# A change to a kernel

A Trainium2 kernel in Tile. Each change is traced through the code before it is run; then its result is given, and at the end why.

## The inputs

From the reference program:

~~~python
D_MODEL = 1024
BATCH = 1
SEQ = 256
DEPTH = 2
HEAD_DIM = 64
N_HEADS_A = 8
N_KV_A = 2
HPG_A = N_HEADS_A // N_KV_A
N_HEADS_B = 8
N_HEADS = N_HEADS_A + N_HEADS_B
WIDTH_A = N_HEADS_A * HEAD_DIM
WIDTH_B = N_HEADS_B * HEAD_DIM
MIX_WIDTH = WIDTH_A + WIDTH_B
KV_A = N_KV_A * HEAD_DIM
IN_SPLITS = (WIDTH_A, KV_A, KV_A, KV_A, KV_A, KV_A, KV_A, N_HEADS_A * 3, WIDTH_B, WIDTH_B, WIDTH_B)
IN_WIDTH = sum(IN_SPLITS)
CMP_LEN = 32
CMP_STRIDE = 16
CMP_HIDDEN = 256
SEL_BLOCK = 64
SEL_TOPK = 16
WIN_A = 512
NSA_QBLOCK = 64
DIL_PAIRS = ((128, 1), (512, 4), (2048, 16))
N_BUCKETS = 32
MAX_DISTANCE = 2048
D_FF = 2816
N_EXPERTS = 8
TOP_K = 2
D_FF_EXPERT = 3584
MOE_CHUNK = 256
RMS_EPS = 1e-6
NEG = -1e30
SCALE = HEAD_DIM ** -0.5
kernel_name = 'hymba_nsa_dilated_moe_trunk'
_drawn_inputs = setup_inputs
def setup_inputs(seed: int = 0) -> dict:
    key = jax.random.key(seed)
    k = jax.random.split(key, 24)
    n_dense = (DEPTH + 1) // 2
    n_moe = DEPTH // 2
    def nrm(kk, shape, scale):
        return jax.random.normal(kk, shape, jnp.float32) * scale
    def gain(kk, shape):
        return 1.0 + 0.02 * jax.random.normal(kk, shape, jnp.float32)
    return {
        'x': nrm(k[0], (BATCH, SEQ, D_MODEL), 1.0),
        'rel_bias': nrm(k[1], (N_BUCKETS, N_HEADS), 0.5),
        'attn_norm': gain(k[2], (DEPTH, D_MODEL)),
        'w_in': nrm(k[3], (DEPTH, D_MODEL, IN_WIDTH), D_MODEL ** -0.5),
        'nsa_q_norm': gain(k[4], (DEPTH, HEAD_DIM)),
        'nsa_k_norm': gain(k[5], (DEPTH, 3, HEAD_DIM)),
        'cmp_pos': nrm(k[6], (DEPTH, 2, CMP_LEN, HEAD_DIM), 0.1),
        'cmp_w1': nrm(k[7], (DEPTH, 2, CMP_LEN * HEAD_DIM, CMP_HIDDEN), (CMP_LEN * HEAD_DIM) ** -0.5),
        'cmp_b1': nrm(k[8], (DEPTH, 2, CMP_HIDDEN), 0.01),
        'cmp_w2': nrm(k[9], (DEPTH, 2, CMP_HIDDEN, HEAD_DIM), CMP_HIDDEN ** -0.5),
        'dil_q_norm': gain(k[10], (DEPTH, HEAD_DIM)),
        'dil_k_norm': gain(k[11], (DEPTH, HEAD_DIM)),
        'out_norm': gain(k[12], (DEPTH, MIX_WIDTH)),
        'w_out': nrm(k[13], (DEPTH, MIX_WIDTH, D_MODEL), MIX_WIDTH ** -0.5),
        'ffn_norm': gain(k[14], (DEPTH, D_MODEL)),
        'ffn_w_gate': nrm(k[15], (n_dense, D_MODEL, D_FF), D_MODEL ** -0.5),
        'ffn_w_up': nrm(k[16], (n_dense, D_MODEL, D_FF), D_MODEL ** -0.5),
        'ffn_w_down': nrm(k[17], (n_dense, D_FF, D_MODEL), D_FF ** -0.5),
        'router_w': nrm(k[18], (n_moe, D_MODEL, N_EXPERTS), D_MODEL ** -0.5),
        'exp_w_gate': nrm(k[19], (n_moe, N_EXPERTS, D_MODEL, D_FF_EXPERT), D_MODEL ** -0.5),
        'exp_w_up': nrm(k[20], (n_moe, N_EXPERTS, D_MODEL, D_FF_EXPERT), D_MODEL ** -0.5),
        'exp_w_down': nrm(k[21], (n_moe, N_EXPERTS, D_FF_EXPERT, D_MODEL), D_FF_EXPERT ** -0.5),
    }
def setup_inputs(seed=0):
    import zlib
    import numpy as np
    out = dict(_drawn_inputs(seed))
    spreads = {}
    factors = {'nsa_k_norm': 3.559, 'cmp_b1': 3.361, 'dil_q_norm': 2.712, 'dil_k_norm': 3.335}
    for name, (base, spread) in spreads.items():
        noise = np.random.default_rng([zlib.crc32(name.encode()), seed]).standard_normal(out[name].shape)
        drawn = base * np.exp(spread * noise) if base else spread * noise
        out[name] = jnp.asarray(drawn.astype(out[name].dtype))
    for name, factor in factors.items():
        out[name] = (out[name] * factor).astype(out[name].dtype)
    return out
~~~

## The kernel

This version passes the check below. Parts that the changes do not touch are left out, as marked.

~~~python
import math
from contextlib import ExitStack
import numpy as np
import concourse.bass as bass
import concourse.tile as tile
from concourse import mybir
from concourse._compat import with_exitstack
F32 = mybir.dt.float32
F32R = mybir.dt.float32r
I32 = mybir.dt.int32
U32 = mybir.dt.uint32
AF = mybir.ActivationFunctionType
# ... lines 13 to 16 left out
S = 256
NT = 2
D = 1024
KD = 8
L = 2
HD = 64
DFF = 2816
KFF = DFF // 128
NE = 8
FE = 3584
EPS = 1e-6
BIG = 1e30
# ... lines 29 to 49 stand in the diff
    def take_raw(self, i):
        self.load(i + 1)
        _, nk, w = self.specs[i]
        return self.raw.pop(i)[:, :nk * w].rearrange("p (k w) -> p k w", w=w)
    def take(self):
        while self.used in self.plain:
            self.used += 1
        raw = self.take_raw(self.used).rearrange("p k w -> p (k w)")
        _, nk, w = self.specs[self.used]
        self.used += 1
# ... lines 60 to 67 stand in the diff
    nc = tc.nc
    pe, act, dve, pool, sp = nc.tensor, nc.scalar, nc.vector, nc.gpsimd, nc.sync
    const = ctx.enter_context(tc.tile_pool(name="const", bufs=1))
    main = ctx.enter_context(tc.tile_pool(name="main", bufs=1))
    ps = ctx.enter_context(tc.tile_pool(name="ps", bufs=2, space=PSUM))
    dram = ctx.enter_context(tc.tile_pool(name="dram", bufs=1, space=DRAM))
    def bank(tag, bufs, name):
        return ps.tile([128, 512], F32, name=name, tag=tag, bufs=bufs)
    def mm_bank(name):
        return bank("mm", MM, name)
    def tr_bank(name):
        return bank("tr", TR, name)
    def cmp_bank(name):
        return bank("cmp", 1, name)
    def acc_bank(name):
        return bank("acc", ACC, name)
    specs, plain, w1_at = [], set(), []
# ... lines 85 to 92 left out
    for l in range(L):
        w = T["w_in"][l]
        for c0, cw in A_CHUNKS:
            cols(w, 0, 4, c0, cw)
            cols(w, 4, 4, c0, cw)
        for i, (c0, cw) in enumerate(B_CHUNKS):
# ... lines 99 to 107 left out
        for k0 in (0, 4):
            for c0 in (0, 512):
                cols(w, k0, 4, c0, 512)
        if l % 2 == 0:
            for c0, cw in FFN_CHUNKS:
                for w in (T["ffn_w_gate"][l // 2], T["ffn_w_up"][l // 2]):
                    cols(w, 0, 4, c0, cw)
                    cols(w, 4, 4, c0, cw)
            for c0 in (0, 512):
                for k0 in range(0, KFF, 4):
# ... lines 118 to 123 stand in the diff
                    for w in (T["exp_w_gate"][l // 2, e], T["exp_w_up"][l // 2, e]):
                        cols(w, 0, 4, c * 512, 512)
                        cols(w, 4, 4, c * 512, 512)
                if i > 0:
# ... lines 128 to 134 stand in the diff
    for t in range(NT):
        sp.dma_start(out=h[t], in_=T["x"][0, t * 128:(t + 1) * 128, :])
# ... lines 137 to 146 stand in the diff
    act.dma_start(out=vec1[R_ON:R_POS], in_=T["out_norm"].rearrange("l (k p) -> (l k) p", p=128))
    act.dma_start(out=vec1[R_POS:R_B1], in_=T["cmp_pos"].rearrange("l v (q r) d -> (l v q) (r d)", r=2))
    act.dma_start(out=vec1[R_B1:R_END], in_=T["cmp_b1"].rearrange("l v (u p) -> (l v u) p", p=128))
    tv1 = tr_bank("tv1")
# ... lines 151 to 156 left out
    def late_constants():
# ... lines 158 to 167 left out
        wr = const.tile([128, KD, NE], F32, name="wr")
        pool.dma_start(out=wr, in_=T["router_w"][0].rearrange("(k p) e -> p k e", p=128))
        tv2 = tr_bank("tv2")
        pe.transpose(tv2[:, :12], vec2.rearrange("p r d -> p (r d)"), ident[:12, :12])
        hg = const.tile([128, 12], F32, name="hg")
        act.activation(hg, tv2[:, :12], AF.Copy)
        qg = const.tile([128, 12], F32, name="qg")
# ... lines 175 to 182 stand in the diff
        cn = apool.tile([16, 512], F32, name="cn", tag="ns", bufs=2)
        pool.dma_start(out=cn, in_=T["c_neg"])
        b = tr_bank("bias")
        pe.matmul(b[0:16, :], relb, oh, start=True, stop=True)
        rv = apool.tile([16, 512], F32, name="rv", tag="pt", bufs=2)
        dve.scalar_tensor_tensor(out=rv, in0=b[0:16, :], scalar=-1.0, in1=cn, op0=ALU.mult, op1=ALU.add)
        sp.dma_start(out=scr, in_=rv)
# ... lines 190 to 196 left out
        for _ in range(3):
# ... lines 198 to 205 left out
    def row_rstd(src, n, name):
        ss = main.tile([128, NT], F32, name="ss", tag="ss_" + name, bufs=2)
        for t in range(NT):
            junk = main.tile([128, D], mybir.dt.bfloat16, name="junk", tag="junk")
            act.activation(junk[:, :n], src[t], AF.Square, accum_out=ss[:, t:t + 1])
        return rsqrt(mean_eps(ss, [128, NT], n, name), [128, NT], name)
    def split_psum(hi, lo, src, scale=None):
        if scale is None:
            act.activation(hi, src, AF.Copy)
            dve.tensor_tensor(out=lo, in0=src, in1=hi.bitcast(F32), op=ALU.subtract)
        else:
            act.activation(hi, src, AF.Copy, scale=scale)
            dve.scalar_tensor_tensor(out=lo, in0=src, scalar=scale, in1=hi.bitcast(F32),
                                     op0=ALU.mult, op1=ALU.subtract)
    def transpose_split(src, row, l, hi, lo, ks):
        for i in range(0, len(ks), 2):
            b = tr_bank("ut").rearrange("p (k t) -> p k t", k=2)
            for j in range(2):
                c = (i + j) * 128
                for t in range(NT):
# ... lines 226 to 238 stand in the diff
                dve.scalar_tensor_tensor(out=f, in0=y[t], scalar=scale[:, t:t + 1], in1=f, op0=ALU.mult, op1=ALU.add)
    def parts():
# ... lines 241 to 246 stand in the diff
        pe.matmul(dst, xh, wl, start=False, stop=last)
    def dense(dst, hi, lo, cw):
        for half in range(2):
            wh, wl = ws.take()
            for kk in range(4):
                k = half * 4 + kk
                for t in range(NT):
# ... lines 254 to 264 stand in the diff
            return tbl[:, hd, last:(last - n * step if last >= n * step else None):-step]
        rs = row_rstd(h, D, "h")
        pa = apool.tile([128, NT, W_A], F32, name="pa", tag="pa")
        pb = apool.tile([128, NT, 1536], F32, name="pb")
        def project(c0, cw, off=0):
# ... lines 270 to 275 left out
        def head_rstd(src, n, name, scale=None):
# ... lines 277 to 289 left out
        def norm_heads(dst, pj, c0, name, paired=False):
# ... lines 291 to 319 left out
        def branch(units, t, qt, kt, vcol, vpj, tbl, o, den):
            J = 128 * (t + 1)
            x0 = 128 * (1 - t)
            nj = t + 1
            def front(u):
                b = tr_bank("sc")
                ns = apool.tile([128, 512], F32, name="ns", tag="ns", bufs=2)
                mn = apool.tile([128, 4], F32, name="mn", tag="mn", bufs=3)
                for i, (hd, p0, qi, ki, _) in enumerate(u):
                    pe.matmul(b[:, i * J:(i + 1) * J], qt[p0:p0 + 64, qi, t * 128:(t + 1) * 128],
# ... lines 330 to 336 stand in the diff
                return u, ns
            def back(ns, k):
                b = tr_bank("pT")
                for i in range(4):
                    pe.transpose(b[:, i * 128:(i + 1) * 128], ns[:, i * 128:(i + 1) * 128], ident)
                pt = apool.tile([128, 512], F32, name="pt", tag="pt", bufs=2)
                if k % 2:
                    act.activation(pt, b, AF.Copy)
                else:
                    dve.tensor_copy(pt, b)
                return pt
            def last(u, pt):
                for i, (hd, p0, qi, ki, vc) in enumerate(u):
                    for j in range(nj):
                        c = (i * nj + j) * 128
                        pe.matmul(o[:, hd * HD:(hd + 1) * HD], pt[:, c:c + 128],
                                  vpj[:, j, vcol + vc:vcol + vc + HD], start=(j == 0), stop=(j == nj - 1))
            for k, u in enumerate(units):
                _, ns = front(u)
                last(u, back(ns, k))
# ... lines 357 to 416 left out
            th = apool.tile([128, 4, 32], F32, name="th")
# ... lines 418 to 446 left out
        def compressed(t, qt, kct, bd):
            b = [tr_bank("cs").rearrange("p (i n) -> p i n", n=128) for _ in range(2)]
            for hd in range(8):
                g, i = divmod(hd, 4)
                pe.matmul(b[g][:, i, 0:16], qt[g * 64:g * 64 + 64, i, t * 128:(t + 1) * 128],
                          kct[g * 64:g * 64 + 64, g, :], start=True, stop=True)
            cs = apool.tile([128, 8, NCMP], F32, name="cs", tag="cs")
# ... lines 454 to 460 stand in the diff
            dve.tensor_tensor(out=cs, in0=cs, in1=mn.unsqueeze(2).to_broadcast([128, 8, NCMP]), op=ALU.subtract)
            act.activation(cp[t][:, :, 0:NCMP], cs, AF.Exp, scale=-1.0)
            den = apool.tile([128, 8], F32, name="cden", tag="cden")
            dve.tensor_reduce(out=den, in_=cp[t][:, :, 0:NCMP], axis=AX.X, op=ALU.add)
            b = tr_bank("cpT")
            pe.transpose(b[:, 0:128], cp[t].rearrange("p i n -> p (i n)"), ident)
            ct = apool.tile([128, 128], F32, name="ct", tag="ct")
            act.activation(ct, b[:, 0:128], AF.Copy)
            o = acc_bank("oc")
# ... lines 470 to 477 stand in the diff
            heads_t(kt[:, 0:1], pa, 768, 1, hg[:, 3 + l * 3:4 + l * 3])
            heads_t(kt[:, 1:2], pa, 1024, 1, hg[:, 4 + l * 3:5 + l * 3])
# ... lines 480 to 484 left out
            for br, vcol in ((1, 896), (2, 1152)):
# ... lines 486 to 488 left out
                for t in range(NT):
                    n = 4 // (t + 1)
                    units = [[(g * 4 + u * n + i, g * 64, u * n + i, br - 1, g * HD) for i in range(n)]
                             for u in range(4 // n) for g in range(2)]
                    o = acc_bank("o")
                    den = apool.tile([128, 8], F32, name="den", tag="den", bufs=2)
# ... lines 495 to 502 stand in the diff
                n = 4 // (t + 1)
                units = [[(2 * (u * n + i) + r, r * 64, u * n + i, u * n + i, (2 * (u * n + i) + r) * HD)
# ... lines 505 to 527 stand in the diff
        group_a(project(*A_CHUNKS[2]))
        ra = row_rstd([oa[:, t, :] for t in range(NT)], 512, "oa")
        norm_heads(project(*B_CHUNKS[0]), pb, B_CHUNKS[0][0], "kb")
        norm_heads(project(*B_CHUNKS[1]), pb, B_CHUNKS[1][0], "qb")
        evacuate(project(*B_CHUNKS[2]), pb, *B_CHUNKS[2])
        po = main.tile([128, 8, S], F32R, name="po", tag="uhi")
# ... lines 534 to 545 stand in the diff
        th = fpool.tile([128, KFF, S], F32R, name="th")
        tl = fpool.tile([128, KFF, S], F32R, name="tl")
        def turn(c0, cw, hc):
            for f in range(0, cw // 128, 2):
                b = tr_bank("fT")
                for j in range(2):
                    for t in range(NT):
                        pe.transpose(b[:, j * S + t * 128:j * S + (t + 1) * 128],
                                     hc[:, t, (f + j) * 128:(f + j + 1) * 128], ident)
                k = c0 // 128 + f
                split_psum(th[:, k:k + 2, :].rearrange("p k t -> p (k t)"),
                           tl[:, k:k + 2, :].rearrange("p k t -> p (k t)"), b)
# ... lines 558 to 564 stand in the diff
            dense(ub, hi, lo, cw)
            hc = fpool.tile([128, NT, 512], F32, name="hc", tag="hc", bufs=2)
            for t in range(NT):
                dve.scalar_tensor_tensor(out=hc[:, t, :cw], in0=ub[t][:, :cw], scalar=rs[:, t:t + 1],
# ... lines 569 to 614 stand in the diff
        sel = mpool.tile([128, NT, NE], F32, name="sel")
        for i in range(2):
            dve.tensor_tensor(out=one[i], in0=ie, in1=per_expert(fx[:, :, i]), op=ALU.is_equal)
# ... lines 618 to 620 left out
        rb = tr_bank("rk")
        pe.matmul(rb[:, 0:NE], tri, sel[:, 0, :], start=True, stop=True)
        pe.matmul(rb[:, NE:2 * NE], ones, sel[:, 0, :], start=True, stop=False)
        pe.matmul(rb[:, NE:2 * NE], tri, sel[:, 1, :], start=False, stop=True)
        pe.matmul(rb[:, 2 * NE:3 * NE], ones, sel[:, 0, :], start=True, stop=False)
        pe.matmul(rb[:, 2 * NE:3 * NE], ones, sel[:, 1, :], start=False, stop=True)
# ... lines 627 to 641 stand in the diff
                    c = slice((k + j) * 128, (k + j + 1) * 128)
                    for t in range(NT):
                        r = so[:, t].rearrange("p i s -> p (i s)")
                        pe.matmul(b[:, j * 256:(j + 1) * 256], vh[t][:, c], r, start=(t == 0), stop=False)
# ... lines 646 to 656 stand in the diff
        dve.tensor_tensor(out=gt[:, 1, :], in0=gt[:, 1, :], in1=gt[:, 0, :], op=ALU.mult)
        gte = mpool.tile([128, NT, NE], F32, name="gte")
# ... lines 659 to 661 left out
        def place(e, so):
            b = tr_bank("pl")
            i = e % 2
            for t in range(NT):
                pe.transpose(b[:, t * 128:(t + 1) * 128], so[:, t, i, :].bitcast(F32), ident)
            for t in range(NT):
                pe.matmul(b[:, 256:257], so[:, t, i, :].bitcast(F32), gte[:, t, e:e + 1],
                          start=(t == 0), stop=(t == NT - 1))
            st = mpool.tile([128, S], F32R, name="st", tag="st", bufs=2)
            act.activation(st, b[:, 0:256], AF.Copy)
            gs = mpool.tile([128, 1], F32, name="gs", tag="gs", bufs=2)
            dve.tensor_copy(gs, b[:, 256:257])
            return st, gs
        most = mpool.tile([128, 1], F32, name="most")
        dve.tensor_reduce(out=most, in_=rb[:, 2 * NE:3 * NE], axis=AX.X, op=ALU.max)
        flag = mpool.tile([128, 1], I32, name="flag")
# ... lines 678 to 699 stand in the diff
                b = mm_bank("eg" if w == 0 else "eu")
                for half in range(2):
                    wh, wl = ws.take()
                    for kk in range(4):
                        k = half * 4 + kk
# ... lines 705 to 721 stand in the diff
            if c == 0:
                state["y"] = [acc_bank("ey") for _ in range(2)]
            y = state["y"]
            for half in range(2):
                wh, wl = ws.take()
                for kk in range(2):
                    k = half * 2 + kk
                    for n in range(2):
# ... lines 730 to 756 stand in the diff
        keep = dram.tile([128, 2 * NT, NE], F32, name="keep")
        sp.dma_start(out=keep, in_=pg.rearrange("p a t e -> p (a t) e"))
        def piece(src, nk, w):
            t = main.tile([128, 2048], F32, name="raw", tag="raw", bufs=4).rearrange("p (k w) -> p k w", w=w)
            sp.dma_start(out=t, in_=src.rearrange("e (k p) f -> p (e k) f", p=128))
            return t
        with tc.For_i(0, NE, 1) as e:
# ... lines 764 to 773 stand in the diff
                for t in range(NT):
                    pe.matmul(b[:, 0:128], vh[t][:, f], so[:, t, :], start=(t == 0), stop=False)
                    pe.matmul(b[:, 0:128], vl[t][:, f], so[:, t, :], start=False, stop=(t == NT - 1))
                act.activation(x[:, k, :], b[:, 0:128], AF.Copy, scale=gain(R_FN, l, k))
            y = [acc_bank("by") for _ in range(2)]
            for n in range(len(MOE_CHUNKS)):
                f = slice(n * 512, (n + 1) * 512)
                gu = []
                for w in ("exp_w_gate", "exp_w_up"):
                    b = mm_bank("bgu")
                    for half in range(2):
                        wt = piece(T[w][l // 2, es, half * 512:(half + 1) * 512, f], 4, 512)
                        for kk in range(4):
# ... lines 787 to 800 stand in the diff
                    wt = piece(T["exp_w_down"][l // 2, es, r0:r0 + 256, :], 2, D)
                    for kk in range(2):
                        k = half * 2 + kk
# ... lines 804 to 806 left out
            b = tr_bank("bp")
            for t in range(NT):
# ... lines 809 to 839 stand in the diff
        else:
            with tc.tile_pool(name=f"moe{l}", bufs=1) as mpool:
                moe(l, mpool, hi, lo)
def _constants():
    pack = np.zeros((128, C_END), np.float32)
# ... lines 845 to 853 stand in the diff
    scaled = np.log(np.maximum(dist, 1).astype(np.float32) / np.float32(16)) / np.float32(math.log(2048 / 16))
    large = np.minimum(16 + (scaled * np.float32(16)).astype(np.int32), 31)
    bucket = np.where(dist < 16, dist, large)
# ... lines 857 to 889 left out
~~~

## The check

Each version is built for the chip and then run in the instruction-level simulator with its race detector on. The run must end, and the outputs must be finite and agree with the reference within bounds. A version can fail by a data race, a semaphore race, a deadlock, NaN or inf, wrong values, a read of memory that it has not written, or a refusal by the build. The simulator fills memory that was never written with NaN and refuses most reads of bytes that still belong to an earlier tile. Tile gives a tile its slot at its first write; tiles of one tag take their slots in the order in which the code first writes them, while other ready work may be reordered; a deadlock over slots is found when the kernel is built. The race detector takes semaphore waits and drains, with what follows from them, as order. Queue order serves between TensorE's matmuls and transposes, except in the row-tile case below; on another engine it does not order a compute instruction's write after an earlier compute instruction's read, whatever the distance. It also counts as data races, when nothing orders them, two engines on one PSUM bank and 32-partition quadrant, reads included; two matmuls from different row tiles of one tiling mode into one bank and quadrant; and two Pool instructions in which different Q7 cores both read or both write the same 16 partitions, the cores being counted from each operand's start partition. A wait on an engine's compute instruction covers its earlier compute instructions. Most reads of SBUF or PSUM bytes last written under another tensor's name are refused, padding included.

## Change 1, to the kernel above

~~~diff
--- before.py
+++ after.py
@@ -29,21 +29,29 @@
 NCMP = 15
 W_A = 1304
 GELU_C = math.sqrt(2.0 / math.pi)
-C_ID, C_TRI, C_IOTA, C_BDM, C_FOLD, C_VALID, C_END = 0, 128, 256, 384, 392, 400, 402
+C_ID, C_TRI, C_IOTA, C_BDM, C_FOLD, C_VALID, C_END = 0, 128, 256, 386, 394, 402, 404
 R_AN, R_FN, R_ON, R_POS, R_B1, R_END = 0, 16, 32, 48, 112, 120
 W1_AFTER = 0
 MM, TR, ACC = 3, 2, 2
+EARLY = 1
+GRAIN = 1024
+N_RAW, SPARE = 4, 5
 class Weights:
     def __init__(self, nc, specs, plain, raw_pool, part_pool, n_raw, n_part):
         self.nc, self.specs, self.plain = nc, specs, plain
         self.raw_pool, self.part_pool = raw_pool, part_pool
         self.n_raw, self.n_part = n_raw, n_part
         self.raw = {}
+        self.spare = {}
         self.loaded = self.used = 0
+        self.grain = GRAIN
     def load(self, upto):
         while self.loaded < min(upto, len(self.specs)):
             src, nk, w = self.specs[self.loaded]
-            t = self.raw_pool.tile([128, 2048], F32, name="raw", tag="raw", bufs=self.n_raw)
+            if self.loaded in self.spare:
+                t = self.raw_pool.tile([128, 2048], F32, name="raw", tag=self.spare[self.loaded])
+            else:
+                t = self.raw_pool.tile([128, 2048], F32, name="raw", tag="raw", bufs=self.n_raw)
             self.nc.sync.dma_start(out=t[:, :nk * w].rearrange("p (k w) -> p k w", w=w), in_=src)
             self.raw[self.loaded] = t
             self.loaded += 1
@@ -60,8 +68,10 @@
         n = nk * w
         hi = self.part_pool.tile([128, 2048], F32R, name="whi", tag="whi", bufs=self.n_part)
         lo = self.part_pool.tile([128, 2048], F32R, name="wlo", tag="wlo", bufs=self.n_part)
-        self.nc.scalar.activation(hi[:, :n], raw, AF.Copy)
-        self.nc.vector.tensor_tensor(out=lo[:, :n], in0=raw, in1=hi[:, :n].bitcast(F32), op=ALU.subtract)
+        for c in range(0, n, self.grain):
+            f = slice(c, min(c + self.grain, n))
+            self.nc.scalar.activation(hi[:, f], raw[:, f], AF.Copy)
+            self.nc.vector.tensor_tensor(out=lo[:, f], in0=raw[:, f], in1=hi[:, f].bitcast(F32), op=ALU.subtract)
         return (hi[:, :n].rearrange("p (k w) -> p k w", w=w), lo[:, :n].rearrange("p (k w) -> p k w", w=w))
 @with_exitstack
 def trunk_kernel(ctx: ExitStack, tc: tile.TileContext, T: dict, out: bass.AP):
@@ -118,6 +128,7 @@
                     cols(T["ffn_w_down"][l // 2], k0, min(4, KFF - k0), c0, 512)
         else:
             seq = [(e, c) for e in range(NE) for c in range(len(MOE_CHUNKS))]
+            first = len(specs)
             for i in range(len(seq) + 1):
                 if i < len(seq):
                     e, c = seq[i]
@@ -128,7 +139,9 @@
                     pe_, pc = seq[i - 1]
                     for r0 in (0, 2):
                         rows(T["exp_w_down"][l // 2, pe_], pc * 4 + r0, 2)
-    ws = Weights(nc, specs, plain, main, main, 4, 3)
+    ws = Weights(nc, specs, plain, main, main, N_RAW, 3)
+    ws.spare = {i: f"x{(i - first) % (N_RAW + SPARE) - N_RAW}" for i in range(first, len(specs))
+                if (i - first) % (N_RAW + SPARE) >= N_RAW}
     h = [main.tile([128, D], F32, name=f"h{t}") for t in range(NT)]
     cc = const.tile([128, C_END], F32, name="cc")
     act.dma_start(out=cc, in_=T["c_pack"])
@@ -137,10 +150,11 @@
     ws.load(4)
     ident = cc[:, C_ID:C_ID + 128]
     tri = cc[:, C_TRI:C_TRI + 128]
-    iota = cc[:, C_IOTA:C_IOTA + 128]
+    iota = cc[:, C_IOTA:C_IOTA + NE]
+    slot = cc[:, C_IOTA + 1:C_IOTA + 129]
+    fold = cc[0:2 * NE, C_FOLD:C_FOLD + NE]
     bdm = cc[:, C_BDM:C_BDM + 8]
     valid = cc[:, C_VALID:C_VALID + 1]
-    fold = cc[:, C_FOLD:C_FOLD + 8]
     vec1 = const.tile([R_END, 128], F32, name="vec1")
     act.dma_start(out=vec1[R_AN:R_FN], in_=T["attn_norm"].rearrange("l (k p) -> (l k) p", p=128))
     act.dma_start(out=vec1[R_FN:R_ON], in_=T["ffn_norm"].rearrange("l (k p) -> (l k) p", p=128))
@@ -175,8 +189,6 @@
         dve.tensor_scalar(out=qg, in0=hg, scalar1=-(HD ** -0.5), scalar2=None, op0=ALU.mult)
         return hg, qg, relb, w2, wr
     scr = dram.tile([16, 512], F32, name="scr")
-    xp = [const.tile([128, 16, 2, 16], F32, name=f"xp{i}") for i in range(2)]
-    cp = [const.tile([128, 8, 16], F32, name=f"cp{i}") for i in range(NT)]
     def bias_rows(apool):
         oh = apool.tile([32, 512], F32, name="oh", tag="ns", bufs=2)
         pool.dma_start(out=oh, in_=T["c_onehot"])
@@ -226,13 +238,13 @@
                     pe.transpose(b[:, j, t * 128:(t + 1) * 128], src[t][:, c:c + 128], ident)
             for j in range(2):
                 split_psum(hi[:, i + j, :], lo[:, i + j, :], b[:, j, :], gain(row, l, ks[i + j]))
-    def lift(row, l, c, hi, lo):
-        ks = range(4 * c, 4 * c + 4)
-        transpose_split([h[t][:, c * 512:(c + 1) * 512] for t in range(NT)], row, l,
-                        hi[:, 4 * c:4 * c + 4, :], lo[:, 4 * c:4 * c + 4, :], ks)
-    def residual(c, y, scale=None):
+    def lift(row, l, c0, cw, hi, lo):
+        ks = range(c0 // 128, (c0 + cw) // 128)
+        k = slice(ks[0], ks[-1] + 1)
+        transpose_split([h[t][:, c0:c0 + cw] for t in range(NT)], row, l, hi[:, k, :], lo[:, k, :], ks)
+    def residual(c0, cw, y, scale=None):
         for t in range(NT):
-            f = h[t][:, c * 512:(c + 1) * 512]
+            f = h[t][:, c0:c0 + cw]
             if scale is None:
                 dve.tensor_tensor(out=f, in0=y[t], in1=f, op=ALU.add)
             else:
@@ -241,6 +253,13 @@
         hi = main.tile([128, KD, S], F32R, name="uhi", tag="uhi")
         lo = main.tile([128, KD, S], F32R, name="ulo", tag="ulo")
         return hi, lo
+    def column_groups(c, fine):
+        return [(0, 256), (256, 256)] if fine and c == 1 else [(0, 512)]
+    def out_banks(bank, cw):
+        if cw == 512:
+            return [bank("y") for _ in range(NT)]
+        b = bank("y")
+        return [b[:, t * cw:(t + 1) * cw] for t in range(NT)]
     def product3(dst, xh, xl, wh, wl, first, last):
         pe.matmul(dst, xh, wh, start=first, stop=False)
         pe.matmul(dst, xl, wh, start=False, stop=False)
@@ -254,11 +273,18 @@
                     c = slice(t * 128, (t + 1) * 128)
                     product3(dst[t][:, :cw], hi[:, k, c], lo[:, k, c], wh[:, kk, :], wl[:, kk, :],
                              k == 0, k == KD - 1)
-    def attention(l, apool, hi, lo):
-        ta = apool.tile([128, 8, 384], F32, name="ta")
-        tb = apool.tile([128, 8, 256], F32, name="tb")
+    def attention(l, apool, hi, lo, after):
+        ta = [main.tile([128, 4, 384], F32, name=f"ta{g}", tag=f"x{g}") for g in range(2)]
+        tb = main.tile([128, 8, 256], F32, name="tb", tag="x3")
+        xp = [apool.tile([128, 16, 2, 16], F32, name=f"xp{i}") for i in range(2)]
+        cp = [apool.tile([128, 8, 16], F32, name=f"cp{i}") for i in range(NT)]
+        for i in range(2):
+            pool.memset(xp[i][:, :, :, NCMP:16], 0.0)
+            pool.memset(cp[i][:, :, NCMP:16], 0.0)
         a0 = scr[:]
-        sp.dma_start(out=ta, in_=bass.AP(tensor=a0.tensor, offset=0, ap=[[1, 128], [512, 8], [1, 384]]))
+        for g in range(2):
+            sp.dma_start(out=ta[g], in_=bass.AP(tensor=a0.tensor, offset=g * 4 * 512,
+                                                ap=[[1, 128], [512, 4], [1, 384]]))
         sp.dma_start(out=tb, in_=bass.AP(tensor=a0.tensor, offset=8 * 512 + 128, ap=[[1, 128], [512, 8], [1, 256]]))
         def back_to_front(tbl, hd, x0, n, step=1):
             last = tbl.shape[-1] - 1 - x0
@@ -330,7 +356,7 @@
                               kt[p0:p0 + 64, ki, 0:J], start=True, stop=True)
                 for i, (hd, p0, qi, ki, _) in enumerate(u):
                     c = slice(i * J, (i + 1) * J)
-                    dve.tensor_tensor_reduce(ns[:, c], b[:, c], back_to_front(tbl, hd, x0, J), 1.0, 3.0e38,
+                    dve.tensor_tensor_reduce(ns[:, c], b[:, c], back_to_front(tbl[hd // 4], hd % 4, x0, J), 1.0, 3.0e38,
                                              ALU.add, ALU.min, mn[:, i:i + 1])
                     act.activation(ns[:, c], ns[:, c], AF.Exp, bias=mn[:, i:i + 1], scale=-1.0,
                                    accum_out=den[:, hd:hd + 1])
@@ -454,7 +480,7 @@
             x0 = 31 + 128 * (1 - t)
             for g in range(2):
                 c = slice(g * 4, g * 4 + 4)
-                dve.tensor_tensor(out=cs[:, c, :], in0=b[g][:, :, 0:NCMP], in1=back_to_front(ta, c, x0, NCMP, 16),
+                dve.tensor_tensor(out=cs[:, c, :], in0=b[g][:, :, 0:NCMP], in1=back_to_front(ta[g], slice(0, 4), x0, NCMP, 16),
                                   op=ALU.add)
             mn = apool.tile([128, 8], F32, name="cmn", tag="cmn")
             dve.tensor_reduce(out=mn, in_=cs, axis=AX.X, op=ALU.min)
@@ -470,8 +496,8 @@
             pe.matmul(o, ct, bd.rearrange("p i d -> p (i d)"), start=True, stop=True)
             combine(o, den, t, 0)
         def group_a(dq):
-            qt = apool.tile([128, 4, S], F32, name="qta")
-            kt = apool.tile([128, 2, S], F32, name="kta")
+            qkt = main.tile([128, 6, S], F32, name="qkta", tag="x2")
+            qt, kt = qkt[:, 0:4], qkt[:, 4:6]
             norm_heads(dq, pa, 0, "qa", paired=True)
             norm_keys()
             heads_t(qt, pa, 0, 4, qg[:, l:l + 1])
@@ -495,8 +521,8 @@
                     branch(units, t, qt, kt, vcol, pa, ta, o, den)
                     combine(o, den, t, br)
         def group_b(ob):
-            qt = apool.tile([128, 4, S], F32, name="qtb")
-            kt = apool.tile([128, 4, S], F32, name="ktb")
+            qkt = main.tile([128, 8, S], F32, name="qktb", tag="x4")
+            qt, kt = qkt[:, 0:4], qkt[:, 4:8]
             heads_t(kt, pb, 512, 4, hg[:, 10 + l:11 + l])
             heads_t(qt, pb, 0, 4, qg[:, 8 + l:9 + l])
             for t in range(NT):
@@ -505,23 +531,25 @@
                           for i in range(n)] for u in range(4 // n) for r in range(2)]
                 o = acc_bank("o")
                 den = apool.tile([128, 8], F32, name="den", tag="den", bufs=2)
-                branch(units, t, qt, kt, 1024, pb, tb, o, den)
+                branch(units, t, qt, kt, 1024, pb, (tb[:, 0:4], tb[:, 4:8]), o, den)
                 rd = apool.tile([128, 8], F32, name="rd", tag="rd", bufs=2)
                 dve.reciprocal(out=rd, in_=den)
                 dve.tensor_tensor(out=ob[:, t, :].rearrange("p (i d) -> p i d", d=HD),
                                   in0=o.rearrange("p (i d) -> p i d", d=HD),
                                   in1=rd.unsqueeze(2).to_broadcast([128, 8, HD]), op=ALU.mult)
-        def w_out(oh, ol, scale, after=None):
+        def w_out(oh, ol, scale, banks, after=None):
             for c in range(2):
                 wh, wl = ws.take()
-                y = [mm_bank("y") for _ in range(NT)]
-                for kk in range(4):
+                for g0, cw in column_groups(c, after is not None):
+                    y = out_banks(banks[c], cw)
+                    g = slice(g0, g0 + cw)
                     for t in range(NT):
-                        s = slice(t * 128, (t + 1) * 128)
-                        product3(y[t], oh[:, kk, s], ol[:, kk, s], wh[:, kk, :], wl[:, kk, :], kk == 0, kk == 3)
-                residual(c, y, scale)
-                if after is not None:
-                    after(c)
+                        for kk in range(4):
+                            s = slice(t * 128, (t + 1) * 128)
+                            product3(y[t], oh[:, kk, s], ol[:, kk, s], wh[:, kk, g], wl[:, kk, g], kk == 0, kk == 3)
+                    residual(c * 512 + g0, cw, y, scale)
+                    if after is not None:
+                        after(c * 512 + g0, cw)
         evacuate(project(*A_CHUNKS[0]), pa, *A_CHUNKS[0])
         kv = compress_load()
         evacuate(project(*A_CHUNKS[1]), pa, *A_CHUNKS[1])
@@ -534,12 +562,12 @@
         transpose_split([oa[:, t, :] for t in range(NT)], R_ON, l, po[:, 0:4], po[:, 4:8], range(4))
         ob = apool.tile([128, NT, 512], F32, name="ob", tag="o")
         group_b(ob)
-        w_out(po[:, 0:4], po[:, 4:8], ra)
+        w_out(po[:, 0:4], po[:, 4:8], ra, (mm_bank, mm_bank))
         po = apool.tile([128, 8, S], F32R, name="pob", tag="pa")
         transpose_split([ob[:, t, :] for t in range(NT)], R_ON, l, po[:, 0:4], po[:, 4:8], range(4, 8))
         rb = row_rstd([ob[:, t, :] for t in range(NT)], 512, "ob")
         hi, lo = parts()
-        w_out(po[:, 0:4], po[:, 4:8], rb, lambda c: lift(R_FN, l, c, hi, lo))
+        w_out(po[:, 0:4], po[:, 4:8], rb, (mm_bank, acc_bank), lambda c0, cw: after(c0, cw, hi, lo))
         return hi, lo
     def ffn(l, fpool, hi, lo):
         rs = row_rstd(h, D, "h")
@@ -558,7 +586,7 @@
         for c0, cw in FFN_CHUNKS:
             gb = [mm_bank("fg") for _ in range(NT)]
             dense(gb, hi, lo, cw)
-            sg = fpool.tile([128, NT, 512], F32, name="sg", tag="sg")
+            sg = main.tile([128, NT, 512], F32, name="sg", tag="x0")
             for t in range(NT):
                 act.activation(sg[:, t, :cw], gb[t][:, :cw], AF.Silu, scale=rs[:, t:t + 1])
             ub = [acc_bank("fu") for _ in range(NT)]
@@ -569,46 +597,43 @@
                                          in1=sg[:, t, :cw], op0=ALU.mult, op1=ALU.mult)
             turn(c0, cw, hc)
         hi, lo = parts()
-        for c in range(2):
-            y = [mm_bank("y") for _ in range(NT)]
+        for c, bank in enumerate((mm_bank, acc_bank)):
+            y = [bank("y") for _ in range(NT)]
             for k in range(KFF):
                 if k % 4 == 0:
                     wh, wl = ws.take()
                 for t in range(NT):
                     s = slice(t * 128, (t + 1) * 128)
                     product3(y[t], th[:, k, s], tl[:, k, s], wh[:, k % 4, :], wl[:, k % 4, :], k == 0, k == KFF - 1)
-            residual(c, y)
-            lift(R_AN, l + 1, c, hi, lo)
+            residual(c * 512, 512, y)
+            lift(R_AN, l + 1, c * 512, 512, hi, lo)
         return hi, lo
     def moe(l, mpool, hi, lo):
-        wrs = mpool.tile([128, KD, 128], F32R, name="wrs")
-        dve.memset(wrs.bitcast(F32), 0.0)
-        split_psum(wrs[:, :, 0:NE], wrs[:, :, 64:64 + NE], wr)
+        wrs = mpool.tile([128, KD, 2 * NE], F32R, name="wrs")
+        split_psum(wrs[:, :, 0:NE], wrs[:, :, NE:2 * NE], wr)
         lt = mm_bank("lt")
-        for i, x in enumerate((hi, lo)):
-            for k in range(KD):
-                pe.matmul(lt[:, 0:S], wrs[:, k, :], x[:, k, :], start=(i + k == 0), stop=(i == 1 and k == KD - 1))
-        ls = mpool.tile([128, S], F32, name="ls")
-        act.activation(ls, lt[:, 0:S], AF.Copy)
-        lb = tr_bank("lg")
+        for k in range(KD):
+            for i, x in enumerate((hi, lo)):
+                pe.matmul(lt[0:2 * NE, 0:S], wrs[:, k, :], x[:, k, :], start=(i + k == 0), stop=(i + k == KD))
+        ls = mpool.tile([2 * NE, S], F32, name="ls")
+        act.activation(ls, lt[0:2 * NE, 0:S], AF.Copy)
+        lb = tr_bank("lg").rearrange("p (t e) -> p t e", e=NE)
         for t in range(NT):
-            pe.matmul(lb[:, t * NE:(t + 1) * NE], ls[:, t * 128:(t + 1) * 128], fold, start=True, stop=True)
-        rs = row_rstd(h, D, "h")
+            pe.matmul(lb[:, t, :], ls[:, t * 128:(t + 1) * 128], fold, start=True, stop=True)
         vh = [mpool.tile([128, D], F32R, name=f"vh{t}") for t in range(NT)]
         vl = [mpool.tile([128, D], F32R, name=f"vl{t}") for t in range(NT)]
-        for t in range(NT):
-            split_psum(vh[t], vl[t], h[t], rs[:, t:t + 1])
-        lg = mpool.tile([128, NT, NE], F32, name="lg")
+        for c in range(2):
+            for t in range(NT):
+                f = slice(c * 512, (c + 1) * 512)
+                split_psum(vh[t][:, f], vl[t][:, f], h[t][:, f])
         mx = mpool.tile([128, NT, 8], F32, name="mx")
         ix = mpool.tile([128, NT, 8], U32, name="ix")
-        dve.tensor_tensor(out=lg, in0=lb[:, 0:NT * NE].rearrange("p (t e) -> p t e", t=NT),
-                          in1=rs.unsqueeze(2).to_broadcast([128, NT, NE]), op=ALU.mult)
         for t in range(NT):
-            dve.max(out=mx[:, t, :], in_=lg[:, t, :])
-            dve.max_index(out=ix[:, t, :], in_max=mx[:, t, :], in_values=lg[:, t, :])
+            dve.max(out=mx[:, t, :], in_=lb[:, t, :])
+            dve.max_index(out=ix[:, t, :], in_max=mx[:, t, :], in_values=lb[:, t, :])
         fx = mpool.tile([128, NT, 8], F32, name="fx")
         dve.tensor_copy(fx, ix)
-        ie = iota[:, :NE].unsqueeze(1).to_broadcast([128, NT, NE])
+        ie = iota.unsqueeze(1).to_broadcast([128, NT, NE])
         def per_expert(v):
             return v.unsqueeze(2).to_broadcast([128, NT, NE])
         one = [mpool.tile([128, NT, NE], F32, name=f"one{i}") for i in range(2)]
@@ -627,15 +652,18 @@
         pos = mpool.tile([128, NT, NE], F32, name="pos")
         dve.scalar_tensor_tensor(out=pos, in0=rb[:, 0:2 * NE].rearrange("p (t e) -> p t e", t=NT), scalar=1.0, in1=sel,
                                  op0=ALU.add, op1=ALU.mult)
-        dve.tensor_scalar(out=pos, in0=pos, scalar1=-1.0, scalar2=None, op0=ALU.add)
+        rs = row_rstd(h, D, "h")
         def gather(e0):
-            so = mpool.tile([128, NT, 2, 128], F32R, name="so", tag="so", bufs=2)
+            so = mpool.tile([128, NT, 2, 128], F32R, name="so", tag="so")
             for i in range(2):
                 for t in range(NT):
-                    dve.tensor_scalar(out=so[:, t, i, :], in0=iota, scalar1=pos[:, t, e0 + i:e0 + i + 1], scalar2=None,
+                    dve.tensor_scalar(out=so[:, t, i, :], in0=slot, scalar1=pos[:, t, e0 + i:e0 + i + 1], scalar2=None,
                                       op0=ALU.is_equal)
-            xh = mpool.tile([128, KD, 256], F32R, name="xh", tag="xh", bufs=2)
-            xl = mpool.tile([128, KD, 256], F32R, name="xl", tag="xl", bufs=2)
+            if e0 % 4 == 0:
+                xh = mpool.tile([128, KD, 256], F32R, name="xh", tag="xh")
+                xl = mpool.tile([128, KD, 256], F32R, name="xl", tag="xl")
+            else:
+                xh, xl = parts()
             for k in range(0, KD, 2):
                 b = tr_bank("ga")
                 for j in range(2):
@@ -646,11 +674,19 @@
                         pe.matmul(b[:, j * 256:(j + 1) * 256], vl[t][:, c], r, start=False, stop=(t == NT - 1))
                 for j in range(2):
                     split_psum(xh[:, k + j, :], xl[:, k + j, :], b[:, j * 256:(j + 1) * 256], gain(R_FN, l, k + j))
-            held[e0] = so, xh, xl
+            b = tr_bank("rl")
+            for i in range(2):
+                for t in range(NT):
+                    pe.matmul(b[:, i:i + 1], so[:, t, i, :].bitcast(F32), rs[:, t:t + 1],
+                              start=(t == 0), stop=(t == NT - 1))
+            rl = mpool.tile([128, 2], F32, name="rl", tag="rl", bufs=2)
+            dve.tensor_copy(rl, b[:, 0:2])
+            held[e0] = so, xh, xl, rl
         held = {}
         gather(0)
         gt = mpool.tile([128, 2, NT], F32, name="gt")
         dve.tensor_tensor(out=gt[:, 1, :], in0=mx[:, :, 1], in1=mx[:, :, 0], op=ALU.subtract)
+        dve.tensor_tensor(out=gt[:, 1, :], in0=gt[:, 1, :], in1=rs, op=ALU.mult)
         act.activation(gt[:, 1, :], gt[:, 1, :], AF.Exp)
         dve.tensor_scalar(out=gt[:, 0, :], in0=gt[:, 1, :], scalar1=1.0, scalar2=None, op0=ALU.add)
         dve.reciprocal(out=gt[:, 0, :], in_=gt[:, 0, :])
@@ -678,22 +714,20 @@
         dve.tensor_scalar(out=flag, in0=most, scalar1=-128.0, scalar2=0.0, op0=ALU.add, op1=ALU.max)
         over = nc.values_load(flag[0:1, 0:1], min_val=0, max_val=128)
         def scatter(st, gs, y):
-            yh = mpool.tile([128, D], F32R, name="yh", tag="yh")
-            yl = mpool.tile([128, D], F32R, name="yl", tag="yl")
             for c in range(2):
                 f = slice(c * 512, (c + 1) * 512)
-                split_psum(yh[:, f], yl[:, f], y[c], gs)
-            for t in range(NT):
-                for c in range(2):
-                    f = slice(c * 512, (c + 1) * 512)
+                yh = mpool.tile([128, 512], F32R, name="yh", tag="yh")
+                yl = mpool.tile([128, 512], F32R, name="yl", tag="yl")
+                split_psum(yh, yl, y[c], gs)
+                for t in range(NT):
                     b = tr_bank("scat")
-                    pe.matmul(b, st[:, t * 128:(t + 1) * 128], yh[:, f], start=True, stop=False)
-                    pe.matmul(b, st[:, t * 128:(t + 1) * 128], yl[:, f], start=False, stop=True)
+                    pe.matmul(b, st[:, t * 128:(t + 1) * 128], yh, start=True, stop=False)
+                    pe.matmul(b, st[:, t * 128:(t + 1) * 128], yl, start=False, stop=True)
                     dve.tensor_tensor(out=h[t][:, f], in0=h[t][:, f], in1=b, op=ALU.add)
         seq = [(e, c) for e in range(NE) for c in range(len(MOE_CHUNKS))]
         state = {}
         def gate_up(e, c):
-            so, xh, xl = held[e - e % 2]
+            so, xh, xl, rl = held[e - e % 2]
             x0 = (e % 2) * 128
             res = []
             for w in range(2):
@@ -705,17 +739,35 @@
                         product3(b, xh[:, k, x0:x0 + 128], xl[:, k, x0:x0 + 128], wh[:, kk, :], wl[:, kk, :],
                                  k == 0, k == KD - 1)
                 if w == 0:
-                    sg = mpool.tile([128, 512], F32, name="esg", tag="esg", bufs=2)
-                    act.activation(sg, b, AF.Silu)
+                    sg = mpool.tile([128, 512], F32, name="esg", tag="esg")
+                    act.activation(sg, b, AF.Silu, scale=rl[:, e % 2:e % 2 + 1])
             hc = mpool.tile([128, 512], F32, name="ehc", tag="ehc", bufs=2)
-            dve.tensor_tensor(out=hc, in0=b, in1=sg, op=ALU.mult)
+            dve.scalar_tensor_tensor(out=hc, in0=b, scalar=rl[:, e % 2:e % 2 + 1], in1=sg, op0=ALU.mult, op1=ALU.mult)
             return hc
-        def turn(hc):
+        def gate_up_all():
+            gb = [mm_bank("eg") for _ in range(NT)]
+            dense(gb, hi, lo, 512)
+            sg = [mpool.tile([128, 512], F32, name="esg", tag=tag) for tag in ("yh", "yl")]
+            for t in range(NT):
+                act.activation(sg[t], gb[t], AF.Silu, scale=rs[:, t:t + 1])
+            ub = [acc_bank("eu") for _ in range(NT)]
+            dense(ub, hi, lo, 512)
+            hc = [mpool.tile([128, 512], F32, name="ehc", tag="ehc", bufs=2) for _ in range(NT)]
+            for t in range(NT):
+                dve.scalar_tensor_tensor(out=hc[t], in0=ub[t], scalar=rs[:, t:t + 1], in1=sg[t],
+                                         op0=ALU.mult, op1=ALU.mult)
+            return hc
+        def turn(hc, so=None):
             b = tr_bank("eT")
             for f in range(4):
-                pe.transpose(b[:, f * 128:(f + 1) * 128], hc[:, f * 128:(f + 1) * 128], ident)
-            th = mpool.tile([128, 4, 128], F32R, name="eth", tag="eth", bufs=2)
-            tl = mpool.tile([128, 4, 128], F32R, name="etl", tag="etl", bufs=2)
+                c = slice(f * 128, (f + 1) * 128)
+                if so is None:
+                    pe.transpose(b[:, c], hc[:, c], ident)
+                else:
+                    for t in range(NT):
+                        pe.matmul(b[:, c], hc[t][:, c], so[:, t, 0, :].bitcast(F32), start=(t == 0), stop=(t == NT - 1))
+            th = mpool.tile([128, 4, 128], F32R, name="eth", tag="eth")
+            tl = mpool.tile([128, 4, 128], F32R, name="etl", tag="etl")
             split_psum(th.rearrange("p f t -> p (f t)"), tl.rearrange("p f t -> p (f t)"), b)
             return th, tl
         def down(e, c, th, tl):
@@ -730,27 +782,28 @@
                         f = slice(n * 512, (n + 1) * 512)
                         product3(y[n], th[:, k, :], tl[:, k, :], wh[:, kk, f], wl[:, kk, f],
                                  c == 0 and k == 0, c == len(MOE_CHUNKS) - 1 and k == 3)
+            if c == 1:
+                state["place"] = place(e, held[e - e % 2][0])
             if c == len(MOE_CHUNKS) - 1:
-                so = held[e - e % 2][0]
-                st, gs = place(e, so)
-                scatter(st, gs, y)
+                scatter(*state["place"], y)
         prev = None
         for i, (e, c) in enumerate(seq):
             if c == 3 and e % 2 == 1 and e + 1 < NE:
                 gather(e + 1)
-            hc = gate_up(e, c)
+            early = i < EARLY
+            hc = gate_up_all() if early else gate_up(e, c)
             if prev is not None:
                 down(*prev)
-            prev = (e, c) + turn(hc)
+            prev = (e, c) + turn(hc, held[0][0] if early else None)
         down(*prev)
         def store():
             for t in range(NT):
                 sp.dma_start(out=out[0, t * 128:(t + 1) * 128, :], in_=h[t])
         store()
         with tc.If(over > 0):
-            beyond(l, mpool, pos, gte, vh, vl)
+            beyond(l, mpool, pos, gte, rs, vh, vl)
             store()
-    def beyond(l, mpool, pos, gte, vh, vl):
+    def beyond(l, mpool, pos, gte, rs, vh, vl):
         pg = mpool.tile([128, 2, NT, NE], F32, name="pg")
         dve.tensor_scalar(out=pg[:, 0], in0=pos, scalar1=-128.0, scalar2=None, op0=ALU.add)
         dve.tensor_copy(pg[:, 1], gte)
@@ -764,10 +817,17 @@
             es = bass.ds(e, 1)
             c = mpool.tile([128, 2 * NT, 1], F32, name="bc", tag="bc")
             sp.dma_start(out=c, in_=keep[:, :, es])
-            so = mpool.tile([128, NT, 128], F32R, name="bso", tag="so", bufs=2)
-            for t in range(NT):
-                dve.tensor_scalar(out=so[:, t, :], in0=iota, scalar1=c[:, t, :], scalar2=None, op0=ALU.is_equal)
-            x = mpool.tile([128, KD, 128], F32, name="bx", tag="xh", bufs=2)
+            so = mpool.tile([128, NT, 128], F32R, name="bso", tag="so")
+            for t in range(NT):
+                dve.tensor_scalar(out=so[:, t, :], in0=slot, scalar1=c[:, t, :], scalar2=None, op0=ALU.is_equal)
+            b = tr_bank("bq")
+            for i in range(2):
+                for t in range(NT):
+                    pe.matmul(b[:, i:i + 1], so[:, t, :].bitcast(F32), c[:, NT + t, :] if i == 0 else rs[:, t:t + 1],
+                              start=(t == 0), stop=(t == NT - 1))
+            gs = mpool.tile([128, 2], F32, name="bgs", tag="rl", bufs=2)
+            dve.tensor_copy(gs, b[:, 0:2])
+            x = mpool.tile([128, KD, 128], F32, name="bx", tag="xh")
             for k in range(KD):
                 b = tr_bank("bg")
                 f = slice(k * 128, (k + 1) * 128)
@@ -787,14 +847,14 @@
                             k = half * 4 + kk
                             pe.matmul(b, x[:, k, :], wt[:, kk, :], start=(k == 0), stop=(k == KD - 1))
                     gu.append(b)
-                sg = mpool.tile([128, 512], F32, name="bsg", tag="esg", bufs=2)
-                act.activation(sg, gu[0], AF.Silu)
+                sg = mpool.tile([128, 512], F32, name="bsg", tag="esg")
+                act.activation(sg, gu[0], AF.Silu, scale=gs[:, 1:2])
                 hc = mpool.tile([128, 512], F32, name="bhc", tag="ehc", bufs=2)
-                dve.tensor_tensor(out=hc, in0=gu[1], in1=sg, op=ALU.mult)
+                dve.scalar_tensor_tensor(out=hc, in0=gu[1], scalar=gs[:, 1:2], in1=sg, op0=ALU.mult, op1=ALU.mult)
                 b = tr_bank("bT")
                 for j in range(4):
                     pe.transpose(b[:, j * 128:(j + 1) * 128], hc[:, j * 128:(j + 1) * 128], ident)
-                ht = mpool.tile([128, 512], F32, name="bht", tag="eth", bufs=2)
+                ht = mpool.tile([128, 512], F32, name="bht", tag="eth")
                 act.activation(ht, b, AF.Copy)
                 for half in range(2):
                     r0 = n * 512 + half * 256
@@ -809,31 +869,23 @@
                 pe.transpose(b[:, t * 128:(t + 1) * 128], so[:, t, :].bitcast(F32), ident)
             st = mpool.tile([128, S], F32, name="bst", tag="st", bufs=2)
             act.activation(st, b[:, 0:256], AF.Copy)
-            b = tr_bank("bq")
-            for t in range(NT):
-                pe.matmul(b[:, 0:1], so[:, t, :].bitcast(F32), c[:, NT + t, :], start=(t == 0), stop=(t == NT - 1))
-            gs = mpool.tile([128, 1], F32, name="bgs", tag="gs", bufs=2)
-            dve.tensor_copy(gs, b[:, 0:1])
-            ys = mpool.tile([128, D], F32, name="bys", tag="yh")
             for m in range(2):
                 f = slice(m * 512, (m + 1) * 512)
-                act.activation(ys[:, f], y[m], AF.Copy, scale=gs)
+                ys = mpool.tile([128, 512], F32, name="bys", tag="yh")
+                act.activation(ys, y[m], AF.Copy, scale=gs[:, 0:1])
                 for t in range(NT):
                     b = tr_bank("bs")
-                    pe.matmul(b, st[:, t * 128:(t + 1) * 128], ys[:, f], start=True, stop=True)
+                    pe.matmul(b, st[:, t * 128:(t + 1) * 128], ys, start=True, stop=True)
                     dve.tensor_tensor(out=h[t][:, f], in0=h[t][:, f], in1=b, op=ALU.add)
-    for i in range(2):
-        dve.memset(xp[i][:, :, :, NCMP:16], 0.0)
-        dve.memset(cp[i][:, :, NCMP:16], 0.0)
     hi, lo = parts()
     for c in range(2):
-        lift(R_AN, 0, c, hi, lo)
+        lift(R_AN, 0, c * 512, 512, hi, lo)
     hg, qg, relb, w2, wr = late_constants()
     for l in range(L):
         with tc.tile_pool(name=f"attn{l}", bufs=1) as apool:
             if l == 0:
                 bias_rows(apool)
-            hi, lo = attention(l, apool, hi, lo)
+            hi, lo = attention(l, apool, hi, lo, lambda c0, cw, hi, lo: lift(R_FN, l, c0, cw, hi, lo))
         if l % 2 == 0:
             with tc.tile_pool(name=f"ffn{l}", bufs=1) as fpool:
                 hi, lo = ffn(l, fpool, hi, lo)
@@ -845,9 +897,9 @@
     r = np.arange(128)
     pack[:, C_ID:C_ID + 128] = np.eye(128)
     pack[:, C_TRI:C_TRI + 128] = r[:, None] < r[None, :]
-    pack[:, C_IOTA:C_IOTA + 128] = r[None, :]
+    pack[:, C_IOTA:C_IOTA + 129] = np.arange(129)[None, :]
     pack[:, C_BDM:C_BDM + 8] = 0.5 * (r[:, None] // 16 == np.arange(8)[None, :])
-    pack[:, C_FOLD:C_FOLD + 8] = r[:, None] % 64 == np.arange(8)[None, :]
+    pack[:, C_FOLD:C_FOLD + NE] = r[:, None] % NE == np.arange(NE)[None, :]
     pack[:, C_VALID] = r >= 31
     d = np.arange(512) - 255
     dist = np.maximum(d, 0)
~~~

### Trace

1. Hunks in order.
- Constants: `C_IOTA` spans 256..385, later offsets move, `C_END` 404.
- `Weights.load`: MoE specs with `(i-first) % 9 >= 4` go to tags x0..x4 of `main`. `take` splits in 1024-column pieces.
- `iota`, `slot` (values 1..128), `fold` on rows 0..15.
- `xp`, `cp` move from `const` to `apool`, with Pool memsets per layer.
- `lift` and `residual` take column ranges; `out_banks` packs two 256-column groups in one bank.
- `ta` (x0, x1), `qkta` (x2), `tb` (x3), `qktb` (x4) and FFN `sg` (x0) move to `main`.
- `w_out` and FFN down use `acc` banks for c=1.
- Router: M=16, `max` reads PSUM, `rs` is applied later through `rl`.
- `so`, `xh`, `xl`, `esg`, `eth`, `etl` drop to one slot; gathers 2 and 6 use `parts()`.
- `gate_up_all` for trip 0; `place` moves to c=1; `scatter` and `beyond` use 512-wide `yh`.

2. Slots and constants. `pos = (rank + 1) * sel`, and the -1 line is removed. `slot` starts at `C_IOTA + 1` and holds 1..128, so rank 0 matches column 0 and unselected tokens (0) match nothing. In `beyond`, `pos - 128` gives 1 for rank 128 and -128 for unselected tokens. The 129 values end at column 384, below `C_BDM` = 386.

3. Router. `wrs[:, :, 0:8]` and `[8:16]` are both written by `split_psum`, so the removed memset leaves no unwritten column. `start=(i + k == 0)` holds only at k=0, i=0; `stop=(i + k == KD)` only at k=7, i=1. `fold[r, e] = (r % 8 == e)` over 16 rows adds hi and lo rows. Are the top-2 indices changed without `rs`? `rs` is positive per token, so the order holds, and `gt[:, 1, :] * rs` restores the scaled gap, both of shape [128, NT]. Is a float32r matmul with 16 output partitions legal? The Trainium skill, PSUM — Partial Sum Buffer, says float32r matmuls force the full column group while silicon works on the written quadrants; it names no minimum M. The output starts at partition 0. A builder check here cannot be read from the printed lines. `max_index` has one PSUM input, `lb`, and `in_max` in SBUF.

4. Deferred norm. `vh`, `vl` now hold raw `h`. `rl[slot, i] = sum so * rs`: groups i=0 then i=1, each t=0 start, t=1 stop, so each closes before the next `start`. Silu takes `scale=rl`, and the up product is multiplied by `rl`. Empty slots get 0 and `xh` = 0, giving 0, no NaN. `row_rstd(h, ...)` is traced before any `scatter` writes `h`.

5. Single-slot tags in MoE. Can `gather(2)` wait on a later reader of `so`? It is traced at trip (1,3). Readers of the first `so`: the gather matmuls, the `rl` matmuls, the early `turn`, `place(0)` in `down(0,1)`, and `place(1)` in `down(1,1)`, traced in trip (1,2). All come earlier. `gather(4)` at (3,3) and `gather(6)` at (5,3) repeat the pattern.
`gather(2)` takes uhi/ulo, last read in `gate_up_all` at trip 0. `gather(4)` takes `xh`, last read at (1,6). `gather(6)` takes uhi, last read at (3,6). `rl` has two slots: gather 0's is read up to (1,6) and reused at (3,3).
`eth`: each trip runs `gate_up`, `down(prev)`, `turn`, so the old `th` is read before the new one is written. `st`, `gs` live from c=1 to c=6 of one expert. No cycle forms.

6. Trip 0. `dense(gb)` takes two weight pieces, `dense(ub)` two more, matching the gate, gate, up, up order of the specs. `ub` holds both `acc` banks and is freed by the two `hc` writes before `down(0,0)` takes them in trip 1. `sg` on yh/yl is freed long before `scatter`. Both `ehc` slots are read by `turn`: `matmul(b[:, c], hc[t][:, c], so[:, t, 0, :])` contracts over tokens and yields [feature, slot] for expert 0, the layout of the transpose. Groups f=0..3 close in turn.

7. Packed bank in `w_out`. For c=1 of the second call, groups (0,256) and (256,256) each take one `acc` bank, with t=0 in columns 0:256 and t=1 in 256:512. Does t=1's `start` clear an open group? The loop now has `for t` outside `for kk`, so t=0 ends at kk=3 first; only bits are cleared, and matmuls complete in program order. The DVE read of `y[0]` against PE writes of `y[1]` is a same-tile, same-bank pair, which Tile serialises. `lift(512,256)` gives ks 4,5 and `lift(768,256)` ks 6,7; with `lift(0,512)` all eight k are written.

8. Tags x0..x4. x0 runs `ta0` (layer 0), six-or-so `sg` tiles, `ta0` (layer 1), then spare raws. Each is written before it is read under its own name, and readers end before the next writer in code order. `take_raw` loads only up to `i + 1`, so spares are traced inside `moe`. Any other `ws.load` call lies in left-out lines. `ta[1]` starts at row 4 of `scr` (offset 2048), and `tbl[hd // 4], hd % 4` picks head 5 as `ta[1][:, 1]`, row 5. `tb` halves map likewise.

9. `xp`, `cp`. They are fresh tiles each layer. Column 15 is zeroed by Pool, which may write SBUF. `cp[t][:, :, 0:NCMP]` is written by the Exp before the full-width transpose, so all 16 columns are written. The four memsets cover 128 partitions from partition 0, so core k writes partitions 16k..16k+15 each time. The writes to `xp` columns 0..14 are left out.

10. Space in bytes per partition. `main`: raw 32768, whi and wlo 49152, `h` 8192, junk 2048, uhi/ulo 16384, x tags 40960; total 149504. FFN pool: 45056 + 8192 = 53248; sum 202752. The Trainium skill, SBUF — State Buffer, gives about 208 KiB usable, leaving about 10,000 for `const` and small statistics. Printed `const` tiles: `cc` 1616, `vec1` 512, `wr` 256, `hg`, `qg` 96; `w2`, `relb` and others are left out. MoE pool: 16384 + 2048 + 16384 + 4096 + 2048 + 4096 + 4096 + 2048 + 1024 + 512 = 52736 plus about 1 KiB. Attention phase grows by 40960 − 34816 = 6144; its total cannot be formed. The printed sums fit, with modest margin.

11. `beyond`. `gs[:, 0]` is the gate and `gs[:, 1]` is `rs` per slot; Silu and `hc` use column 1, `ys` column 0. The `bufs` of tags so, xh, esg, eth, rl match their uses in `moe`. `ys` is one slot per m, read before the next write.

12. Weighing. No step leads to a fault. The open risks are build-side: SBUF space with about 10 KiB left for partly unprinted tiles, and the 16-partition float32r matmul. The riskiest new access is the two-group `acc` bank in `w_out`, closed by `for t in range(NT):` standing outside `for kk in range(4):`; next is single-slot `so`, closed by `if c == 1: state["place"] = place(...)`. The version is expected to pass.

Verdict before the run: it passes the check (chance of passing: 68 in 100).

### Result

The version passed the check.

## Why change 1 passed

A near version deadlocked:

~~~text
DeadlockException: Deadlock detected!
Tile so_6266 (needed by I-6267, InstTensorScalarPtr from kernel.py::664) is waiting for a slot of tag 'so' (without tag= or offset=, a tile's tag is its name) of pool 'moe1' (bufs=1); all of that tag's slots are held by so_4766.
Tile ehc_6695 (needed by I-6696, InstTensorScalarPtr from kernel.py::749) is waiting for a slot of tag 'ehc' (without tag= or offset=, a tile's tag is its name) of pool 'moe1' (bufs=2); all of that tag's slots are held by ehc_6416, ehc_6560.
[cut]
~~~

From that version to this one:

~~~diff
--- before.py
+++ after.py
@@ -599,17 +599,13 @@
         hi, lo = parts()
         for c, bank in enumerate((mm_bank, acc_bank)):
-            groups = [(g0, cw, out_banks(bank, cw)) for g0, cw in column_groups(c, True)]
-            for k0 in range(0, KFF, 4):
-                wh, wl = ws.take()
-                for g0, cw, y in groups:
-                    g = slice(g0, g0 + cw)
-                    for t in range(NT):
-                        for k in range(k0, min(k0 + 4, KFF)):
-                            s = slice(t * 128, (t + 1) * 128)
-                            product3(y[t], th[:, k, s], tl[:, k, s], wh[:, k - k0, g], wl[:, k - k0, g],
-                                     k == 0, k == KFF - 1)
-            for g0, cw, y in groups:
-                residual(c * 512 + g0, cw, y)
-                lift(R_AN, l + 1, c * 512 + g0, cw, hi, lo)
+            y = [bank("y") for _ in range(NT)]
+            for k in range(KFF):
+                if k % 4 == 0:
+                    wh, wl = ws.take()
+                for t in range(NT):
+                    s = slice(t * 128, (t + 1) * 128)
+                    product3(y[t], th[:, k, s], tl[:, k, s], wh[:, k % 4, :], wl[:, k % 4, :], k == 0, k == KFF - 1)
+            residual(c * 512, 512, y)
+            lift(R_AN, l + 1, c * 512, 512, hi, lo)
         return hi, lo
     def moe(l, mpool, hi, lo):
@@ -787,5 +783,5 @@
                         product3(y[n], th[:, k, :], tl[:, k, :], wh[:, kk, f], wl[:, kk, f],
                                  c == 0 and k == 0, c == len(MOE_CHUNKS) - 1 and k == 3)
-            if c == 2:
+            if c == 1:
                 state["place"] = place(e, held[e - e % 2][0])
             if c == len(MOE_CHUNKS) - 1:
~~~

The weakest place is the tag `so`, which this change cuts to one slot (`tag="so"` without `bufs=2`). The rule comes from the code and the slot allocation: a tile gets the slot only once every reader of the previous tile has run, so those readers must not depend on work that stands behind the new tile's first write.

`gather(2)` is traced under `if c == 3 and e % 2 == 1`, at the head of trip (1,3). `down(*prev)` lags one trip. With `if c == 1:`, `place(1)`, the last reader of the first `so`, sits in `down(1,1)`, traced in trip (1,2), ahead of the gather.

The near version had `if c == 2:`. There `place(1)` falls in `down(1,2)`, traced in trip (1,3) after `gather(2)` and `gate_up(1,3)`. The message fits: `so_6266` waits for the only slot, held by `so_4766`, and `ehc_6695` waits for `ehc_6416` and `ehc_6560`. The message is cut, but the printed code closes the cycle: `place(1)` first writes `tr_bank("pl")`, which in the order of tag `tr` comes after `tr_bank("ga")` of `gather(2)`, and the matmuls into that bank read the new `so`. Tile found it while building, so no program existed.

The kernel before the change had `place` at the last chunk, protected by `bufs=2` on `so`. The other hunk of the diff rewrites the FFN down projection and touches no tile of pool `moe1`. The one-line change alone is not run; the pass settles nothing about the chip.

The trace in hindsight. Step 5 decided it: it listed the readers of the first `so` and put `place(1)` in trip (1,2), before `gather(2)` at (1,3). Step 12 named that line but ranked it second, behind the packed `acc` bank.

Step 8 is false in one sentence: it says that any other `ws.load` call lies in left-out lines, but `ws.load(4)` is printed in the diff. That call loads only the first four specs, none of them a spare, so the step's conclusion stands. Step 1 is loose twice: only the second `w_out` call uses `acc` banks for c=1, and `out_banks` packs the two token tiles of one 256-column group in a bank, as step 7 states correctly.

Step 8's "six-or-so `sg` tiles" was a guess, since `FFN_CHUNKS` is left out; whether further `ws.load` calls stand in left-out lines was not seen. Step 5's trips (1,6), (3,6) assumed seven MoE chunks (3584 / 512); step 9 left the `xp` writes unseen; step 10's sums (149504, 202752, 52736) recount correctly but omit unprinted tiles.

The result settles that the build accepts the SBUF total and the 16-partition float32r matmul.

To carry over. When a change cuts a tag to one slot in a loop whose stages lag by a trip, write down the trip in which the old tile's last reader is traced and check that it precedes the next tile's first write.
